# A change to a kernel

A Trainium2 kernel in raw Bass. Each change is traced through the code before it is run; then its result is given, and at the end why.

## The inputs

From the reference program:

~~~python
D_MODEL = 1024
BATCH = 1
SEQ = 512
DEPTH = 2
N_A = DEPTH // 2
N_B = DEPTH - N_A
HEAD_DIM = 64
MEM_LEN = 256
N_MEM_HEADS = 4
MEM_WIDTH = N_MEM_HEADS * HEAD_DIM
MIX_WIDTH = D_MODEL - MEM_WIDTH
CONV_CH = MIX_WIDTH
CONV_WIDTH = 31
N_FOX_HEADS = MIX_WIDTH // HEAD_DIM
D_FF = 2816
FFN_CONV_WIDTH = 3
BLOCK_Q = 128
RMS_EPS = 1e-6
LN_EPS = 1e-5
ROPE_THETA = 10000.0
N_SB_HEADS = D_MODEL // (2 * HEAD_DIM)
N_DSA_HEADS = D_MODEL // (2 * HEAD_DIM)
N_IDX_HEADS = 4
IDX_DIM = 64
DSA_TOPK_MAX = 256
N_DIFF_HEADS = D_MODEL // (2 * HEAD_DIM)
DIFF_DIM = HEAD_DIM
D_FF_2 = ((-(-8 * D_MODEL // 3)) + 255) // 256 * 256
SB_W = N_SB_HEADS * HEAD_DIM
DSA_W = N_DSA_HEADS * HEAD_DIM
EVEN_SPLITS = (SB_W, SB_W, SB_W, DSA_W, HEAD_DIM, HEAD_DIM, N_IDX_HEADS * IDX_DIM, IDX_DIM, N_IDX_HEADS)
EVEN_IN = sum(EVEN_SPLITS)
EVEN_OUT = SB_W + DSA_W
DIFF_W = N_DIFF_HEADS * 2 * DIFF_DIM
N_EVEN = (DEPTH + 1) // 2
N_ODD = DEPTH // 2
ALPHA = (2 * DEPTH) ** 0.25
def setup_inputs(seed=0):
    out = dict(first_inputs(seed))
    for name, value in second_inputs(seed + 1).items():
        if name != "x":
            out[name + "_2"] = value
    return out
def setup_inputs(seed=0):
    import zlib
    import numpy as np
    out = dict(_drawn_inputs(seed))
    spreads = {}
    factors = {'b_glu': 3.468,
     'ln_b': 3.742,
     'g_kv': 2.741,
     'g_mem': 8.0,
     'b_mod_2': 4.014,
     'lam_q1_2': 6.522,
     'lam_k1_2': 5.073,
     'lam_q2_2': 4.9,
     'lam_k2_2': 8.0,
     'subln_g_2': 22.841,
     'b_dw_f': 3.641}
    for name, (base, spread) in spreads.items():
        noise = np.random.default_rng([zlib.crc32(name.encode()), seed]).standard_normal(out[name].shape)
        drawn = base * np.exp(spread * noise) if base else spread * noise
        out[name] = jnp.asarray(drawn.astype(out[name].dtype))
    for name, factor in factors.items():
        out[name] = (out[name] * factor).astype(out[name].dtype)
    return out
~~~

## The kernel

This version passes the check below. Parts that the changes do not touch are left out, as marked.

~~~python
import itertools
import math
from contextlib import ExitStack
import concourse.bass as bass
from concourse import mybir
F32 = mybir.dt.float32
F32R = mybir.dt.float32r
B16 = mybir.dt.bfloat16
I32 = mybir.dt.int32
ACT = mybir.ActivationFunctionType
ALU = mybir.AluOpType
AX = mybir.AxisListType
P = 128
# ... lines 14 to 16 left out
QT = SEQ // P
# ... lines 18 to 26 left out
RING = 6
OUT_BANK = 7
# ... lines 29 to 38 left out
STRIP = 256
# ... lines 40 to 50 left out
def build(nc, a, out):
    ctx = ExitStack()
    with ctx:
# ... lines 54 to 65 left out
        before = sb("before", [P, P])
# ... lines 67 to 83 left out
        eps_rms, eps_ln = small[:, 0:1], small[:, 1:2]
# ... lines 85 to 177 left out
        with ExitStack() as main:
            difQ = sb("difQ", [P, 8, SEQ], F32, main)
            difK = sb("difK", [P, 8, SEQ], F32, main)
            difV = sb("difV", [P, QT, D], F32, main)
            pick_mean = sb("pick_mean", [P, 8, 32], F32, main)
# ... lines 183 to 192 left out
        ps = ctx.enter_context(nc.psum_tensor("ps", [P, 8, SEQ], F32))
        angle = probsT[:, :, :, :].rearrange("p a b n -> p (a b) n")
        ff_tmp = tmpB[:, 2:4, :]
        def col(name, k):
            k = k + row_of[name]
            return cols[:, k:k + 1] if isinstance(k, int) else cols[:, bass.ds(k, 1)]
# ... lines 199 to 228 left out
        bank_read = [Signal("bank_read%d" % b, "pool") for b in range(RING)]
# ... lines 230 to 233 left out
        scaled, normed, gate_ready = Signal("scaled", "dve"), Signal("normed", "dve"), Signal("gate_ready", "dve")
        heads_taken, rows_in = Signal("heads_taken", "act"), Signal("rows_in", "pe")
        summed, sums_in, turned_heads = Signal("summed", "pe"), Signal("sums_in", "pe"), Signal("turned_heads", "pe")
        logits_in, turned_in, value_in = Signal("logits_in", "pe"), Signal("turned_in", "pe"), Signal("value_in", "pe")
# ... lines 238 to 246 left out
        squares, roots, highs = Signal("squares", "act"), Signal("roots", "act"), Signal("highs", "act")
# ... lines 248 to 253 left out
        sums_added, acc_ready, inverted = Signal("sums_added", "dve"), Signal("acc_ready", "dve"), Signal("inverted", "dve")
# ... lines 255 to 365 left out
        class Run:
# ... lines 367 to 389 left out
            def multiply_gated(self, pe, pair, srcH, srcL, gate):
# ... lines 391 to 394 left out
                def high(tile, k):
                    dst, operands = into[tile]
                    pe.matmul(dst, *operands(wH, srcH, k), start=(k == order[0]), stop=False)
# ... lines 398 to 400 left out
                def low(tile, k):
                    dst, operands = into[tile]
                    return pe.matmul(dst, *operands(wH, srcL, k), start=False, stop=(k == order[-1]))
# ... lines 404 to 474 left out
        class Gate:
# ... lines 476 to 478 left out
            def high(self, pe, k):
                if 0 <= k - self.first < self.tiles:
                    pe.wait_ge(self.signal_high.sem, self.high0 + k - self.first + 1)
            def low(self, pe, k):
                if 0 <= k - self.first < self.tiles:
                    pe.wait_ge(self.signal_low.sem, self.low0 + k - self.first + 1)
# ... lines 485 to 819 left out
        class TakeFF(Take):
# ... lines 821 to 832 left out
            def bias(self, s, f):
# ... lines 834 to 858 left out
            def low(self, dve, s):
                dve.wait_ge(ff_high.sem, self.gate.high0 + s + 1)
                dve.tensor_tensor(gL[:, s, :], ff_tmp[:, s % 2, :], gH[:, s, :].bitcast(F32), ALU.subtract).then_inc(ff_low.sem, 1)
            def vector(self, dve):
# ... lines 863 to 865 left out
                for s in range(self.count + 1):
                    u, v = s % 2, (s - 1) % 2
                    if s < self.count:
# ... lines 869 to 871 left out
                        for tile in st.tiles:
                            dve.wait_ge(tile_done.sem, tile.done)
                            last = dve.tensor_tensor(ff_up[:, 2 * u + tile.f, :], ps[:, tile.bank, :], rstd[:, :], ALU.mult)
                            last.then_inc(bank_read[tile.bank].sem, 1)
# ... lines 876 to 901 left out
            def vector_plain(self, dve):
                for s, st in self.numbered():
# ... lines 904 to 907 left out
                    dve.sem_inc(bank_read[gate_in.bank].sem, 1)
                    dve.tensor_tensor(ff_tmp[:, s % 2, :], ps[:, value.bank, :], tmpB[:, s % 2, :], ALU.mult).then_inc(ff_prod.sem, 1)
                    dve.drain().then_inc(bank_read[value.bank].sem, 1)
# ... lines 911 to 923 left out
        def sum_quarters(pe, bank, weight, src, start, stop):
            for g in range(QT):
                last = pe.matmul(ps[GROUP * g:GROUP * g + GROUP, bank, 0:P], weight[:, 0:GROUP], src[:, g * P:g * P + P], start=start, stop=stop)
            return last
        def spread_quarters(pe, bank, src, row=0):
            for g in range(QT):
                r = GROUP * g + row
                last = pe.matmul(ps[:, bank, g * P:g * P + P], ident[:, r:r + 1].broadcast_to([P, P]), src, start=True, stop=True)
            return last
        def keep_busy(pe, bank, count):
            for _ in range(count):
                pe.matmul(ps[:, bank, 0:P], ident[:, :], ident[:, :], start=True, stop=True)
# ... lines 936 to 943 left out
        class LateRoot(Parts):
# ... lines 945 to 955 left out
            def root(self, act):
                fetch_root(act)
                act.wait_ge(summed.sem, self.summed0 + 1)
                act.activation(rstd[:, :], ps[:, 7, :], ACT.Sqrt, bias=eps_rms).then_inc(roots.sem, 1)
                if self.columns:
                    act.wait_ge(summed.sem, self.summed0 + 2)
                    act.activation(rstd_col, ps[:, 6, 0:QT], ACT.Sqrt, bias=eps_rms).then_inc(roots.sem, 1)
            def invert(self, dve):
                dve.wait_ge(roots.sem, self.root0 + 1)
                dve.reciprocal(rstd[:, :], rstd[:, :])
                if self.columns:
                    dve.wait_ge(roots.sem, self.root0 + 2)
                    dve.reciprocal(rstd_col, rstd_col)
                dve.drain().then_inc(inverted.sem, 1)
        class NormParts(Parts):
# ... lines 971 to 981 left out
            def tensor(self, pe):
# ... lines 983 to 988 left out
                if self.bname:
                    for tile in last:
                        pe.wait_ge(bank_read[tile.bank].sem, tile.read)
                        done = sum_quarters(pe, 6, mean_of, xT[:, KD - 2 + tile.f, :], False, tile.f == 1)
                    done.then_inc(summed.sem, 1)
                for tile in last:
                    pe.wait_ge(squares.sem, self.take.square0 + KD - 1 + tile.f)
                    done = sum_quarters(pe, 7, mean_of, tmpA[:, tile.slot, :], False, tile.f == 1)
                done.then_inc(summed.sem, 1)
                if self.bname:
                    pe.wait_ge(means.sem, self.mean0 + 1)
                    pe.wait_ge(squares.sem, self.square0 + 1)
                    spread_quarters(pe, 6, quarter_mean).then_inc(spread_out.sem, 1)
                pe.wait_ge(bank_read[self.following.bank].sem, self.following.free)
                keep_busy(pe, self.following.bank, 4 if self.bname else 6)
                if self.bname:
                    pe.wait_ge(roots.sem, self.root0 + 1)
                else:
                    pe.wait_ge(inverted.sem, self.inverted0 + 1)
                spread_quarters(pe, 7, quarter_inv).then_inc(spread_out.sem, 1)
            def scalar(self, act):
                act.wait_ge(summed.sem, self.summed0 + 1)
                if self.bname:
                    act.activation(quarter_mean, ps[:, 6, 0:P], ACT.Copy).then_inc(means.sem, 1)
                    act.activation(quarter_square, ps[:, 6, 0:P], ACT.Square).then_inc(squares.sem, 1)
                    act.wait_ge(inverted.sem, self.inverted0 + 1)
                    act.activation(quarter_inv, quarter_std, ACT.Sqrt).then_inc(roots.sem, 1)
                else:
                    act.activation(quarter_std, ps[:, 7, 0:P], ACT.Sqrt, bias=eps_rms).then_inc(roots.sem, 1)
                for k in range(KD):
                    act.wait_ge(parts.sem, self.part0 + k + 1)
                    if self.modulated:
                        to_shift = shift_col[:, k:k + 1] if self.bname else mod[:, self.shift + k:self.shift + k + 1]
                        to_scale = mod_plus[:, self.scale + k:self.scale + k + 1]
                        act.activation(hH[:, k, :], xT[:, k, :], ACT.Identity, bias=to_shift, scale=to_scale).then_inc(highs.sem, 1)
                        act.wait_ge(lows.sem, self.gate.low0 + k - 3)
                        act.activation(tmpA[:, k % 4, :], xT[:, k, :], ACT.Identity, bias=to_shift, scale=to_scale).then_inc(plains.sem, 1)
# ... lines 1026 to 1037 left out
            def low(self, dve, k):
                if self.modulated:
                    dve.wait_ge(plains.sem, self.plain0 + k + 1)
                    dve.tensor_tensor(hL[:, k, :], tmpA[:, k % 4, :], hH[:, k, :].bitcast(F32), ALU.subtract).then_inc(lows.sem, 1)
            def vector(self, dve):
                if self.bname:
# ... lines 1044 to 1049 left out
                    dve.wait_ge(squares.sem, self.square0 + 1)
# ... lines 1051 to 1055 left out
                    dve.reciprocal(quarter_std, quarter_var).then_inc(inverted.sem, 1)
                    dve.wait_ge(spread_out.sem, self.spread0 + 1)
                    self.centre(dve, 0)
                else:
                    dve.wait_ge(roots.sem, self.root0 + 1)
                    dve.reciprocal(quarter_inv, quarter_std).then_inc(inverted.sem, 1)
# ... lines 1062 to 1142 left out
        class Pair:
            def __init__(self, q, k, values, out, ready, keys=SEQ, masked=True, row=None, blend=False, folded=False):
# ... lines 1145 to 1147 left out
                self.heads = 1 if blend else 2
        class PairGate:
# ... lines 1150 to 1152 left out
            def high(self, pe, k):
                if k in self.order:
                    pe.wait_ge(highs.sem, self.high0 + self.order.index(k) + 1)
            def low(self, pe, k):
                if k in self.order:
                    pe.wait_ge(lows.sem, self.low0 + self.order.index(k) + 1)
        class Gates(Parts):
            def __init__(self, *gates):
                self.gates, self.gate = gates, self
            def high(self, pe, k):
                for g in self.gates:
                    g.high(pe, k)
            def low(self, pe, k):
                for g in self.gates:
# ... lines 1167 to 1175 stand in the diff
                n = len(self.units)
                self.deep, self.outs, self.first_use = n if deep is None else deep, outs or [OUT_BANK] * len(pairs), dict(first_use)
                self.banks = [(sets if t < self.deep else deep_sets)[t % len(sets if t < self.deep else deep_sets)] for t in range(n)]
                self.buffers = list(sets) + [b for b in deep_sets or () if b not in sets]
                lags = [1 if t >= self.deep else 0 for t in range(n)]
                self.slots = n + 3 + lags[-1]
                self.scaled_at, self.turned_at, self.valued_at, self.taken_at = [[[t for t in range(n) if t + later + lags[t] == s]
                                                                                  for s in range(self.slots + 2)] for later in (0, 1, 2, 3)]
                self.logits0, self.max0, self.exp0 = logits_in.reserve(2 * n), max_in.reserve(2 * n), exp_in.reserve(2 * n)
                self.scaled0, self.turned0, self.tact0 = scaled.reserve(n), turned_in.reserve(2 * n), turned_act.reserve(2 * n)
                self.value0 = value_in.reserve(n)
                self.gate = PairGate(pairs) if norm is None else norm.attach(pairs)
                self.taken0 = heads_taken.reserve(len(pairs)) if norm else 0
                self.before = [(bank_read[b], bank_read[b].count) for first in sets for b in (first, first + 1) if b < RING]
                self.last_split, self.last_fill = last_split, fill[-1].strips[-1].tiles[-1] if fill else None
                self.late = late
                self.late_takes = len(set(self.outs)) > 1 and self.norm is None
                self.plan(pace)
            def plan(self, pace):
# ... lines 1195 to 1200 left out
                upto = pace or self.slots
# ... lines 1202 to 1216 left out
            def bank(self, t):
                return self.banks[t]
# ... lines 1219 to 1225 left out
            def logits(self, pe, t):
# ... lines 1227 to 1231 left out
                if not used:
                    for signal, count in self.first_use.get(bank, ()):
                        pe.wait_ge(signal.sem, count)
# ... lines 1235 to 1248 left out
            def turn(self, pe, t):
                n, pair, qt = self.units[t]
                pe.wait_ge(scaled.sem, self.scaled0 + t + 1)
                for hh in range(pair.heads):
                    for k in range(self.seen(t) // P):
                        mm = pe.transpose(ps[:, self.bank(t) + hh, k * P:k * P + P], self.prob(t, hh)[:, k * P:k * P + P], ident[:, :])
                    if t >= self.deep:
                        mm.then_inc(turned_in.sem, 2 // pair.heads)
                if t < self.deep:
                    mm.then_inc(turned_in.sem, 2)
            def value(self, pe, t):
                n, pair, qt = self.units[t]
                pe.wait_ge(turned_act.sem, self.tact0 + 2 * t + 2)
                if t == 0 and self.values_ready:
                    self.values_ready(pe)
                if qt == 0:
                    used = [e for e in range(n) if self.outs[e] == self.outs[n]]
                    if not used:
                        for signal, count in self.first_use.get(self.outs[n], ()):
                            pe.wait_ge(signal.sem, count)
                    elif self.norm is None:
# ... lines 1270 to 1275 stand in the diff
                        lo, rows = (0, P) if pair.blend else (hh * DH, DH)
                        mm = pe.matmul(self.out(n)[lo:lo + rows, qt * P:qt * P + P], pair.values(k, hh),
                                       self.turns[:, t % 2, hh, k * P:k * P + P], start=(k == 0), stop=(k == blocks - 1))
                mm.then_inc(value_in.sem, 1)
            def filling(self, pe):
                for run in self.fill:
                    for st in run.strips:
                        for tile in st.tiles:
                            yield from run.tile_steps(pe, tile, *self.source)
            def tensor(self, pe):
                for signal, count in self.before:
                    pe.wait_ge(signal.sem, count)
# ... lines 1288 to 1303 stand in the diff
                        self.value(pe, t)
                    for _ in range(self.steps[s] - half):
                        next(fill)
                    if self.norm:
                        self.norm.tensor_slot(pe, s)
                    if self.beside:
                        self.beside.tensor_slot(pe, s)
                if self.outs[-2] != OUT_BANK:
                    if self.norm is None:
                        pe.wait_ge(lows.sem, self.gate.low0 + len(self.pairs) - 1)
                    else:
                        pe.wait_ge(heads_taken.sem, self.taken0 + len(self.pairs) - 1)
                if self.beside:
                    self.beside.tensor_rest(pe)
            def copy_turned(self, act, t):
                heads, seen, bank = self.units[t][1].heads, self.seen(t), self.bank(t)
                step = 1 if t >= self.deep else heads
                act.wait_ge(value_in.sem, self.value0 + t - 1)
                for hh in range(0, heads, step):
                    act.wait_ge(turned_in.sem, self.turned0 + 2 * t + 2 * (hh + step) // heads)
                    act.activation(self.turns[:, t % 2, hh:hh + step, 0:seen], ps[:, bank + hh:bank + hh + step, 0:seen], ACT.Copy
                                   ).then_inc(turned_act.sem, 2 * step // heads)
            def scalar(self, act):
                units = len(self.units)
                for s in range(self.slots + 1):
                    done = [self.units[t][0] for t in self.taken_at[s] if self.units[t][2] == QT - 1]
# ... lines 1330 to 1335 left out
                    if s < units:
                        n, pair, qt = self.units[s]
                        seen, bank = self.seen(s), self.bank(s)
                        for hh in range(2):
# ... lines 1340 to 1342 left out
                            act.activation(to, ps[:, bank + hh, 0:seen] if pair.row is None else to, ACT.Exp, bias=neg_max[:, c:c + 1],
                                           scale=1.0 if pair.row is None else -1.0, accum_out=row_sum[:, c:c + 1]).then_inc(exp_in.sem, 1)
# ... lines 1345 to 1358 left out
                    if self.late:
                        self.late.scalar_slot(act, s)
# ... lines 1361 to 1364 left out
            def scale(self, dve, t):
                n, pair, qt = self.units[t]
# ... lines 1367 to 1378 left out
                    dve.tensor_scalar(first, first, inv[:, 0:1], None, ALU.mult)
                    dve.tensor_scalar(second, second, inv[:, 1:2], None, ALU.mult).then_inc(scaled.sem, 1)
            def vector(self, dve):
                units = len(self.units)
                for s in range(self.slots + 1):
                    if s < units:
                        n, pair, qt = self.units[s]
                        seen, bank = self.seen(s), self.bank(s)
                        for hh in range(2):
                            c = self.mine(s) + hh
                            m = neg_max[:, c:c + 1]
                            dve.wait_ge(logits_in.sem, self.logits0 + 2 * s + hh + 1)
                            if pair.row is None:
                                dve.tensor_reduce(m, ps[:, bank + hh, 0:seen], AX.X, ALU.max, negate=True).then_inc(max_in.sem, 1)
                            else:
                                row = chosen[:, qt, 0:seen] if pair.row == "chosen" else pair.row(dve, hh, qt)[:, 0:seen]
                                dve.tensor_tensor_reduce(out=self.prob(s, hh)[:, 0:seen], in0=ps[:, bank + hh, 0:seen], in1=row, scale=-1.0,
                                                         scalar=-LOWEST, op0=ALU.add, op1=ALU.min, accum_out=m).then_inc(max_in.sem, 1)
                    for t in self.scaled_at[s]:
                        if t >= self.deep:
                            self.scale(dve, t)
                    if not self.late_takes:
                        for t in self.taken_at[s]:
                            if self.units[t][2] == QT - 1:
                                self.take_vector(dve, self.units[t][0])
# ... lines 1404 to 1407 left out
                    for tile in self.copies[s - 1] if s else ():
                        if tile is tile.strip.tiles[-1] and (tile is not self.last_fill or self.last_split is None):
                            split_low(dve, tile.strip.n + 2)
                    if self.last_split and s == self.last_split[1]:
                        split_low(dve, self.last_fill.strip.n + 2)
                    for t in self.scaled_at[s]:
                        if t < self.deep:
                            self.scale(dve, t)
                    if self.late_takes and s:
                        for t in self.taken_at[s - 1]:
                            if self.units[t][2] == QT - 1:
                                self.take_vector(dve, self.units[t][0])
                    if self.norm:
                        self.norm.vector_slot(dve, s)
                    if self.late:
                        self.late.vector_slot(dve, s)
# ... lines 1424 to 1427 left out
            def take_scalar(self, act, n):
                act.wait_ge(value_in.sem, self.value0 + QT * n + QT)
                if self.norm is None:
# ... lines 1431 to 1433 left out
            def take_vector(self, dve, n):
                if self.norm is None:
# ... lines 1436 to 1438 left out
        class NormGate(PairGate):
            def __init__(self, norm, pairs):
                super().__init__(pairs)
                self.norm = norm
            def high(self, pe, k):
                if k == 0:
                    pe.wait_ge(normed.sem, self.norm.normed0 + HeadNorm.FIRST)
# ... lines 1446 to 1523 stand in the diff
                    dve.memset(pick_mean[:, :, :], 0.0)
# ... lines 1525 to 1545 stand in the diff
            def load(self, pool):
                pool.wait_ge(gate_ready.sem, self.forget.ready0 + 1)
                pool.dma_start(gate_kept, gate[0:FOX, :]).then_inc(gate_stored, 16)
                pool.wait_ge(gate_stored, 16)
                for p in range(FOX // 2):
                    if p >= 2:
                        pool.wait_ge(max_in.sem, self.mixed.max0 + 8 * (self.first + p - 1))
# ... lines 1553 to 1555 left out
        class Tokens:
            def __init__(self, tiles, arrived, first):
                self.tiles, self.arrived, self.first = tiles, arrived, first
                self.root0, self.normed0 = roots.reserve(len(tiles)), normed.reserve(len(tiles))
            def statistics(self, act, junk):
                for t, (src, to) in enumerate(self.tiles):
# ... lines 1562 to 1565 left out
                    act.activation(tok_std[:, c:c + 1], tok_sum[:, c:c + 1], ACT.Sqrt, bias=eps_rms, scale=1.0 / D).then_inc(roots.sem, 1)
            def scale(self, dve):
                for t, (src, to) in enumerate(self.tiles):
                    c = self.first + t
                    dve.wait_ge(roots.sem, self.root0 + t + 1)
                    dve.reciprocal(tok_inv[:, c:c + 1], tok_std[:, c:c + 1])
                    dve.drain()
                    dve.tensor_scalar(to, src, tok_inv[:, c:c + 1], None, ALU.mult).then_inc(normed.sem, 1)
        GAINS = 2 * KD
        class TokenGate:
# ... lines 1576 to 1579 left out
            def turn(self, pe, k):
                if k == 0:
                    pe.wait_ge(normed.sem, self.tokens.normed0 + QT)
# ... lines 1583 to 1587 left out
            def high(self, pe, k):
                if k == 0:
                    self.turn(pe, 0)
                if k == KD - 2:
                    self.between(pe)
                if k + 1 < KD:
                    self.turn(pe, k + 1)
                pe.wait_ge(highs.sem, self.high0 + k + 1)
            def low(self, pe, k):
                pe.wait_ge(lows.sem, self.low0 + k + 1)
            def take_high(self, act, k):
                act.wait_ge(turned_heads.sem, self.turned0 + k + 1)
                act.activation(hH[:, k, :], ps[:, 6 + k % 2, :], ACT.Copy, scale=col("g_mix", k)).then_inc(highs.sem, 1)
# ... lines 1601 to 1604 left out
        class RawTurn:
# ... lines 1606 to 1608 left out
            def steps(self, pe):
                for k in range(KD):
                    pe.wait_ge(heads_taken.sem, self.taken0 + k - 1)
# ... lines 1612 to 1615 left out
            def take(self, act, k):
                act.wait_ge(turned_heads.sem, self.turned0 + k + 1)
                act.activation(xT[:, k, :], ps[:, 6 + k % 2, :], ACT.Copy).then_inc(heads_taken.sem, 1)
        class MemTurn:
# ... lines 1620 to 1623 left out
            def steps(self, pe):
                pe.wait_ge(normed.sem, self.tokens.normed0 + 2)
                pe.wait_ge(heads_taken.sem, self.raw_turn.taken0 + KD)
# ... lines 1627 to 1646 left out
        class Modulation:
# ... lines 1648 to 1675 left out
            def form(self, pe, p):
                pe.wait_ge(mod_summed.sem, self.summed0 + p + 1)
                pe.wait_ge(mod_taken.sem, self.taken0 + p)
# ... lines 1679 to 1695 left out
            def settle(self, pe, p):
                pe.wait_ge(mod_taken.sem, self.taken0 + p + 1)
            def bias(self, dve):
                dve.wait_ge(mod_taken.sem, self.taken0 + MOD_PARTS)
# ... lines 1700 to 1746 left out
        class Conv:
# ... lines 1748 to 1768 left out
            def bank(self, j):
                return 7 - (j - self.BY_PE[0]) % 2
# ... lines 1771 to 1798 left out
            def begin(self, act, j, glu):
                if j in self.BY_PE:
                    act.wait_ge(taps_summed.sem, self.summed0 + 2 * (j - self.BY_PE[0]) + 2)
                    act.activation(conv_y[:, j, :], ps[:, self.bank(j), :], ACT.Identity, bias=col("b_dw_a", j)).then_inc(conv_begun.sem, 1)
# ... lines 1803 to 1822 left out
        class ConvNorm(Parts):
# ... lines 1824 to 1837 left out
            def square(self, act, j):
                act.wait_ge(convolved.sem, self.conv.done0 + j + 1)
                act.wait_ge(summed.sem, self.summed0 + j - 3)
                act.activation(tmpA[:, j % 4, :], conv_y[:, j, :], ACT.Square).then_inc(squares.sem, 1)
# ... lines 1842 to 1844 left out
            def sum_squares(self, pe, j):
                pe.wait_ge(squares.sem, self.square0 + j + 1)
                self.add_quarters(pe, P, tmpA[:, j % 4, :], j == 0, j == NCONV - 1).then_inc(summed.sem, 1)
            def spread_mean(self, pe):
                pe.wait_ge(self.free[0][0].sem, self.free[0][1])
                pe.wait_ge(means.sem, self.mean0 + 1)
                pe.wait_ge(squares.sem, self.square0 + NCONV + 1)
                spread_quarters(pe, 0, quarter_mean).then_inc(spread_out.sem, 1)
            def spread_root(self, pe):
                pe.wait_ge(self.free[1][0].sem, self.free[1][1])
                pe.wait_ge(roots.sem, self.root0 + 1)
                spread_quarters(pe, 1, quarter_inv).then_inc(spread_out.sem, 1)
            def scalar_means(self, act):
                act.wait_ge(summed.sem, self.summed0 + NCONV)
                act.activation(quarter_square, ps[:, self.SUMS, 0:P], ACT.Square, scale=self.WIDTH).then_inc(squares.sem, 1)
                act.activation(quarter_mean, ps[:, self.SUMS, 0:P], ACT.Copy, scale=self.WIDTH).then_inc(means.sem, 1)
            def scalar(self, act):
                act.wait_ge(inverted.sem, self.inverted0 + 1)
                act.activation(quarter_inv, quarter_std, ACT.Sqrt).then_inc(roots.sem, 1)
                for k in range(NCONV):
                    act.wait_ge(parts.sem, self.part0 + k + 1)
                    act.activation(gH[:, k, :], conv_y[:, k, :], ACT.Silu, bias=col("ln_b", k)).then_inc(highs.sem, 1)
                    act.wait_ge(lows.sem, self.gate.low0 + k - 3)
                    act.activation(tmpB[:, k % 4, :], conv_y[:, k, :], ACT.Silu, bias=col("ln_b", k)).then_inc(plains.sem, 1)
# ... lines 1869 to 1871 left out
            def low(self, dve, k):
                dve.wait_ge(plains.sem, self.plain0 + k + 1)
                dve.tensor_tensor(gL[:, k, :], tmpB[:, k % 4, :], gH[:, k, :].bitcast(F32), ALU.subtract).then_inc(lows.sem, 1)
# ... lines 1875 to 1898 left out
        class ConvGate(Parts):
            def __init__(self, norm, pairs):
                self.norm, self.pairs, self.gate = norm, pairs, self
            def high(self, pe, k):
                if k >= NCONV:
                    if k == NCONV + 1:
                        self.norm.spread_mean(pe)
                    self.pairs.high(pe, k)
                else:
                    self.norm.gate.high(pe, k)
            def low(self, pe, k):
                if k == NCONV:
                    self.norm.spread_root(pe)
                (self.pairs if k >= NCONV else self.norm.gate).low(pe, k)
# ... lines 1913 to 2221 left out
        class Stick(Stage):
            apart = False
            FIRST = {0: 0, 1: 512, 3: 896, 2: 1024}
            PAIRS = 4
# ... lines 2226 to 2235 left out
            def bank(self, i):
                return 7 - i % 2
# ... lines 2238 to 2275 left out
            def values(self, pe, i):
                pe.wait_ge(stick_wt.sem, self.wt0 + 4 * i + 3)
                if i == 0:
                    self.taken(pe, self.runs[2])
                    pe.wait_ge(relus.sem, self.choose.relu0 + len(self.choose.units))
# ... lines 2281 to 2340 left out
        class Output(Stage):
# ... lines 2342 to 2353 left out
            def load(self, pool, mixed):
                pool.wait_ge(value_in.sem, mixed.value0 + len(mixed.units))
# ... lines 2356 to 2360 left out
            def turn(self, pe, n):
                h, t = n // QT, n % QT
                bank, tile = self.blocks[n]
                if tile is not None:
                    pe.wait_ge(bank_read[bank].sem, tile.read)
# ... lines 2366 to 2373 left out
            def tensor(self, pe):
# ... lines 2375 to 2379 left out
                pe.wait_ge(bank_read[self.last_tile.bank].sem, self.last_tile.read)
                sum_quarters(pe, self.MEANS, mean_of, xT[:, KD - 1, :], False, True).then_inc(summed.sem, 1)
                pe.wait_ge(weighted.sem, take.weighted0 + 4)
                self.turn(pe, 0)
                pe.wait_ge(squares.sem, take.square0 + KD)
                sum_quarters(pe, self.STATS, mean_of, tmpA[:, self.last_tile.slot, :], False, True).then_inc(summed.sem, 1)
                for n in range(1, 4):
                    self.turn(pe, n)
                pe.wait_ge(roots.sem, self.root0 + 1)
# ... lines 2389 to 2395 left out
                for n in range(4, KD):
                    if n == KD - 2:
                        pe.wait_ge(means.sem, self.mean0 + 1)
                    if n == KD - 1:
                        pe.wait_ge(inverted.sem, self.inverse0 + 1)
                    self.turn(pe, n)
                    self.correct(pe, n)
            def scalar(self, act):
                act.wait_ge(summed.sem, self.summed0 + 1)
                act.activation(quarter_square, ps[:, self.MEANS, 0:P], ACT.Square).then_inc(squares.sem, 1)
                act.activation(quarter_mean, ps[:, self.MEANS, 0:P], ACT.Copy, scale=row_marks[:, 0:1]).then_inc(means.sem, 1)
                act.wait_ge(variance_in.sem, self.variance0 + 1)
                act.activation(quarter_std, quarter_var, ACT.Sqrt).then_inc(roots.sem, 1)
                act.wait_ge(inverted.sem, self.inverse0 + 1)
# ... lines 2410 to 2414 left out
            def vector(self, dve):
                mixed = accq[:, P:2 * P]
                dve.wait_ge(squares.sem, self.square0 + 1)
# ... lines 2418 to 2422 left out
                dve.wait_ge(roots.sem, self.root0 + 1)
# ... lines 2424 to 2432 left out
                dve.drain().then_inc(inverted.sem, 1)
# ... lines 2434 to 2469 left out
        opening.norm = ConvNorm(opening.conv)
        mem_mixed.before.append((conv_begun, opening.conv.begun0 + NCONV))
        heads = (gH, gL)
        modulation = Modulation()
        def conv_ff(l, residual, last, aside=None):
# ... lines 2475 to 2480 left out
        last = TakeResidual(then="split")
# ... lines 2482 to 2496 left out
        rest = Run("A", 5, KD, lambda s: strip_of(w_b if order[s][0] == "q" else w, order[s][1] * STRIP),
# ... lines 2498 to 2514 left out
        mixed = Mixed([mem_pair(q_mem1[:, p, :], 1, p, 6 + p, made(ahead, 0, p)) for p in range(2)] + [fox_pair(p) for p in range(6)],
                      (3, 5), (rest,), pace=22, values_ready=fox_values_ready, deep=24, deep_sets=(0, 3, 5),
                      outs=[2, OUT_BANK] * 4, first_use={b: [(bank_read[e], bank_read[e].count) for e in late]
                                                         for b, late in ((0, (0, 1)), (2, (2,)))},
                      last_split=(23, 24), late=forget.take)
# ... lines 2520 to 2523 left out
        last = TakeResidual(then="squares")
# ... lines 2525 to 2553 left out
        mixed = Mixed([sparse_pair(p) for p in range(4)], (1, 3, 5), values_ready=sparse_values_ready, deep=0, deep_sets=(1, 3, 5),
                      outs=[0, OUT_BANK, 0, OUT_BANK], first_use={5: [(lows, stick.gate.low0 + stick.PAIRS)]})
        mixed.before.append((stick_wt, stick.wt0 + 4 * stick.PAIRS))
        residual, last = TakeResidual(modulate(0, 2), "sums"), TakeResidual(modulate(0, 5), "sums")
        Products(Gates(stick.gate, mixed.gate), Run("A", 4, KD, plain(a["w_out_even_2"][0]), residual), source=heads)
# ... lines 2559 to 2562 left out
        def dif_take(first):
            return TakeRope(lambda s, f: (difK if f else difQ)[:, first + s, :], lambda f: 1.0 if f else SCALE)
# ... lines 2565 to 2568 left out
        rest = Run("A", 6, KD, strip_pairs(2), dif_take(2))
# ... lines 2570 to 2577 left out
        def dif_pair(p):
            run, s = (ahead, p) if p < 2 else (rest, p - 2)
            return Pair(difQ[:, p, :], difK[:, p, :], lambda k, hh: difV[:, k, p * P:p * P + P], p,
                        both(made(run, s, 0), made(run, s, 1)), row=dif_row(p), blend=True, folded=True)
        def dif_values_ready(pe):
# ... lines 2583 to 2590 stand in the diff
        Products(Gates(mixed.gate), Run("A", 4, KD, plain(a["w_out_odd_2"][0]), residual, lead=3), source=heads)
        gated_ff(1, residual, last)
        output = Output(last)
        vector_loads, first_vector_loads = [], []
        for name, v in vectors:
# ... lines 2596 to 2620 left out
        def _(pool):
# ... lines 2622 to 2653 left out
            pool.wait_ge(value_in.sem, fox_mixed.value0 + len(fox_mixed.units))
            pool.wait_ge(max_in.sem, fox_mixed.max0 + 2 * len(fox_mixed.units))
# ... lines 2656 to 2708 left out
~~~

## The check

Each version is built for the chip and then run in the instruction-level simulator with its race detector on. The run must end, and the outputs must be finite and agree with the reference within bounds. A version can fail by a data race, a semaphore race, a deadlock, NaN or inf, wrong values, a read of memory that it has not written, or a refusal by the build. The simulator fills memory that was never written with NaN and refuses most reads of bytes that still belong to an earlier tile. The race detector takes semaphore waits and drains, with what follows from them, as order. Queue order serves between TensorE's matmuls and transposes, except in the row-tile case below; on another engine it does not order a compute instruction's write after an earlier compute instruction's read, whatever the distance. It also counts as data races, when nothing orders them, two engines on one PSUM bank and 32-partition quadrant, reads included; two matmuls from different row tiles of one tiling mode into one bank and quadrant; and two Pool instructions in which different Q7 cores both read or both write the same 16 partitions, the cores being counted from each operand's start partition. A wait on an engine's compute instruction covers its earlier compute instructions. Most reads of SBUF or PSUM bytes last written under another tensor's name are refused, padding included.

## Change 1, to the kernel above

~~~diff
--- before.py
+++ after.py
@@ -1167,9 +1167,8 @@
                     g.low(pe, k)
         class Mixed(Stage):
             def __init__(self, pairs, sets, fill=(), pace=None, values_ready=None, apart=False, source=(hH, hL), norm=None, beside=None, probs=tmpB, turns=probsT,
-                         busy=(), busy_bank=0, deep=None, deep_sets=None, outs=None, first_use=(), last_split=None, late=None):
+                         deep=None, deep_sets=None, outs=None, first_use=(), last_split=None, late=None):
                 super().__init__()
-                self.busy, self.busy_bank = dict(busy), busy_bank
                 self.pairs, self.sets, self.fill, self.apart, self.source = pairs, sets, fill, apart, source
                 self.values_ready, self.norm, self.beside, self.probs, self.turns = values_ready, norm, beside, probs, turns
                 self.units = [(n, pair, qt) for n, pair in enumerate(pairs) for qt in range(QT)]
@@ -1270,6 +1269,8 @@
                         pe.wait_ge(lows.sem, self.gate.low0 + used[-1] + 1)
                     else:
                         pe.wait_ge(heads_taken.sem, self.taken0 + used[-1] + 1)
+                    if self.norm is not None:
+                        self.norm.rows_gone(pe, n)
                 blocks = self.seen(t) // P
                 for k in range(blocks):
                     for hh in range(pair.heads):
@@ -1288,16 +1289,10 @@
                 fill, units = self.filling(pe), len(self.units)
                 for s in range(self.slots):
                     half = -(-self.steps[s] // 2)
-                    logits_wait, turns_wait = self.busy.get(s, (0, 0))
-                    if s in self.busy and self.norm:
-                        signal, count = self.norm.free[1]
-                        pe.wait_ge(signal.sem, count)
-                    keep_busy(pe, self.busy_bank, logits_wait)
                     if s < units:
                         self.logits(pe, s)
                     for _ in range(half):
                         next(fill)
-                    keep_busy(pe, self.busy_bank, turns_wait)
                     for t in self.turned_at[s]:
                         self.turn(pe, t)
                     for t in self.valued_at[s]:
@@ -1446,78 +1441,75 @@
                 if k == 1:
                     self.norm.mean(pe, 1)
                 if k == HeadNorm.FIRST:
-                    self.norm.spread(pe, HeadNorm.FIRST)
+                    for n in self.norm.heads[1]:
+                        self.norm.spread(pe, n)
                 super().high(pe, k)
         class HeadNorm:
-            FIRST, SPREAD, LOWS = 6, 5, 3
+            FIRST, MEAN, SPREAD, LOW, LAST = 5, 22, (25, 26, 27, 28, 29), (30, 31, 32, 33, 34), 35
+            MEAN_BANK, ROWS_BANK = (2, 6), (2, 2, OUT_BANK, OUT_BANK, OUT_BANK, 4, 5, OUT_BANK)
+            AFTER_HEAD, BEFORE_HEAD = {2: 5}, {6: 2, 7: 5}
             def attach(self, pairs):
                 n = len(pairs)
                 self.square0, self.mean0, self.root0 = squares.reserve(n), summed.reserve(2), roots.reserve(2)
                 self.inverse0, self.spread0, self.normed0 = inverted.reserve(2), rows_in.reserve(n), normed.reserve(n)
                 self.taken0 = heads_taken.count
                 self.heads = [range(0, self.FIRST), range(self.FIRST, n)]
-                self.units = QT * n
-                self.free = [(bank_read[b], bank_read[b].count) for b in range(2)]
                 self.gate = NormGate(self, pairs)
                 return self.gate
-            def bank(self, n):
-                return 0 if n < self.FIRST else 13 - n
             def quarters(self, batch):
                 return (acc, accq)[batch][:, 0:P]
             def mean(self, pe, batch):
-                if batch == 0:
-                    for signal, count in self.free:
-                        pe.wait_ge(signal.sem, count)
                 heads = self.heads[batch]
                 for n in heads:
                     pe.wait_ge(squares.sem, self.square0 + n + 1)
-                    last = sum_quarters(pe, (0, 6)[batch], pick_mean[:, n, :], difK[:, n, :], n == heads[0], n == heads[-1])
+                    last = sum_quarters(pe, self.MEAN_BANK[batch], pick_mean[:, n, :], difK[:, n, :], n == heads[0], n == heads[-1])
                 last.then_inc(summed.sem, 1)
-            def spread(self, pe, first):
-                for n in (first,) if first < self.FIRST else (first, first + 1):
-                    batch = 0 if n < self.FIRST else 1
-                    pe.wait_ge(inverted.sem, self.inverse0 + batch + 1)
-                    pe.wait_ge(normed.sem, self.normed0 + (n if n < self.FIRST else n - 1))
-                    spread_quarters(pe, self.bank(n), self.quarters(batch), n).then_inc(rows_in.sem, 1)
+            def spread(self, pe, n):
+                pe.wait_ge(inverted.sem, self.inverse0 + (0 if n < self.FIRST else 1) + 1)
+                if n < self.FIRST:
+                    pe.wait_ge(normed.sem, self.normed0 + n)
+                if n in self.AFTER_HEAD:
+                    pe.wait_ge(heads_taken.sem, self.taken0 + self.AFTER_HEAD[n] + 1)
+                spread_quarters(pe, self.ROWS_BANK[n], self.quarters(0 if n < self.FIRST else 1), n).then_inc(rows_in.sem, 1)
+            def rows_gone(self, pe, n):
+                if n in self.BEFORE_HEAD:
+                    pe.wait_ge(normed.sem, self.normed0 + self.BEFORE_HEAD[n])
             def tensor_slot(self, pe, s):
-                after = s - QT * self.FIRST
-                if after == 2:
+                if s == self.MEAN:
                     self.mean(pe, 0)
-                if 0 <= after - self.SPREAD < self.FIRST:
-                    self.spread(pe, after - self.SPREAD)
+                if s in self.SPREAD:
+                    self.spread(pe, self.SPREAD.index(s))
             def take_scalar(self, act, n, product):
                 act.activation(difQ[:, n, :], product, ACT.Copy).then_inc(heads_taken.sem, 1)
                 act.drain()
                 act.activation(difK[:, n, :], difQ[:, n, :], ACT.Square).then_inc(squares.sem, 1)
             def root(self, act, batch):
                 act.wait_ge(summed.sem, self.mean0 + batch + 1)
-                act.activation(self.quarters(batch), ps[:, (0, 6)[batch], 0:P], ACT.Sqrt, bias=eps_ln).then_inc(roots.sem, 1)
+                act.activation(self.quarters(batch), ps[:, self.MEAN_BANK[batch], 0:P], ACT.Sqrt, bias=eps_ln).then_inc(roots.sem, 1)
             def high(self, act, n):
                 act.wait_ge(normed.sem, self.normed0 + n + 1)
                 act.activation(gH[:, n, :], difK[:, n, :], ACT.Copy).then_inc(highs.sem, 1)
             def scalar_slot(self, act, s):
-                after = s - QT * self.FIRST
-                if after == 3:
+                if s == self.MEAN + 1:
                     self.root(act, 0)
-                if 0 <= after - self.SPREAD < self.FIRST:
-                    self.high(act, after - self.SPREAD)
-                if after == 11:
+                if s in self.SPREAD:
+                    self.high(act, self.SPREAD.index(s))
+                if s == self.LAST:
                     self.root(act, 1)
-                    self.high(act, 6)
-                    self.high(act, 7)
+                    for n in self.heads[1]:
+                        self.high(act, n)
             def invert(self, dve, batch):
                 dve.wait_ge(roots.sem, self.root0 + batch + 1)
                 dve.reciprocal(self.quarters(batch), self.quarters(batch)).then_inc(inverted.sem, 1)
             def normalise(self, dve, n):
                 dve.wait_ge(heads_taken.sem, self.taken0 + n + 1)
                 dve.wait_ge(rows_in.sem, self.spread0 + n + 1)
-                dve.scalar_tensor_tensor(difK[:, n, :], difQ[:, n, :], col("subln", 0), ps[:, self.bank(n), :], ALU.mult, ALU.mult
+                dve.scalar_tensor_tensor(difK[:, n, :], difQ[:, n, :], col("subln", 0), ps[:, self.ROWS_BANK[n], :], ALU.mult, ALU.mult
                                          ).then_inc(normed.sem, 1)
             def low(self, dve, n):
                 dve.wait_ge(highs.sem, self.gate.high0 + n + 1)
                 dve.tensor_tensor(gL[:, n, :], difK[:, n, :], gH[:, n, :].bitcast(F32), ALU.subtract).then_inc(lows.sem, 1)
             def vector_slot(self, dve, s):
-                after = s - QT * self.FIRST
                 if s == 0:
                     g = col("subln", 0)
                     dve.tensor_scalar(g, g, 1.0 - LAMBDA_INIT, None, ALU.mult)
@@ -1525,21 +1517,18 @@
                     dve.drain()
                     for n in range(8):
                         dve.memset(pick_mean[:, n, n:n + 1], 1.0 / P)
-                if after == 4:
+                if s == self.MEAN + 2:
                     self.invert(dve, 0)
-                n = after - self.SPREAD
-                if 0 <= n < self.FIRST:
-                    self.normalise(dve, n)
-                if 0 < n <= self.LOWS:
-                    self.low(dve, n - 1)
-                if after == 11:
-                    for n in range(self.LOWS, self.FIRST):
+                if s in self.SPREAD:
+                    self.normalise(dve, self.SPREAD.index(s))
+                if s in self.LOW:
+                    self.low(dve, self.LOW.index(s))
+                if s == self.LAST:
+                    self.invert(dve, 1)
+                    for n in self.heads[1]:
+                        self.normalise(dve, n)
+                    for n in self.heads[1]:
                         self.low(dve, n)
-                    self.invert(dve, 1)
-                    self.normalise(dve, 6)
-                    self.normalise(dve, 7)
-                    self.low(dve, 6)
-                    self.low(dve, 7)
         class GateRows:
             def __init__(self, forget, mixed, first):
                 self.forget, self.mixed, self.first = forget, mixed, first
@@ -2583,8 +2572,9 @@
             for st in dif_values.strips:
                 for tile in st.tiles:
                     dif_values.take.ready(pe, tile)
-        mixed = Mixed([dif_pair(p) for p in range(8)], (3, 5), (rest,), pace=24, values_ready=dif_values_ready, norm=HeadNorm(), busy={**{s: (3, 2) for s in range(26, 32)}, 32: (0, 8)}, busy_bank=1,
-                      outs=[2, OUT_BANK] * 4, first_use={2: [(bank_read[2], bank_read[2].count)]}, last_split=(35, 35))
+        mixed = Mixed([dif_pair(p) for p in range(8)], (3, 5), (rest,), pace=24, values_ready=dif_values_ready, norm=HeadNorm(), deep=24, deep_sets=(3, 5, 0),
+                      outs=[2, OUT_BANK] * 4, first_use={b: [(bank_read[e], bank_read[e].count) for e in late] for b, late in ((0, (0, 1)), (2, (2,)))},
+                      last_split=(35, 35))
         use_banks(*range(RING))
         dif_mixed = mixed
         residual, last = TakeResidual(modulate(1, 2), "sums"), TakeLast(modulate(1, 5), ("ln_ffn_g", KD))
~~~

### Trace

1. Hunks in order.
 - `Mixed.__init__`: the `busy` and `busy_bank` arguments go.
 - `value`: `self.norm.rows_gone(pe, n)` is added before a head that reuses an output bank.
 - `tensor`: the `keep_busy` fillers and the `norm.free[1]` wait go.
 - `NormGate.high`: heads 5, 6 and 7 are spread at k = 5 instead of heads 6 and 7 separately.
 - `HeadNorm`: batches become 0..4 and 5..7. The first mean is in bank 2 at slot 22, its rows in banks 2, 2, 7, 7, 7 at slots 25..29, and the last rows in banks 4, 5, 7. Lows of the first batch are in slots 30..34 and the tail stays at slot 35.
 - Call: `deep=24, deep_sets=(3, 5, 0)`, plus `first_use` for bank 0.

2. Unit schedule. There are 8 pairs and QT = 4, so 32 units. Units 0..23 alternate sets 3 and 5; units 24..31 take 3, 5, 0, 3, 5, 0, 3, 5, each with its next bank. The lag is 1 from unit 24, so `slots` = 32 + 3 + 1 = 36. Unit 23 is turned at slot 24, valued at 25 and taken at 26. Unit 24 is turned at 26, valued at 27 and taken at 28. Unit 31 is turned at 33, valued at 34 and taken at 35.

3. Does a deep unit overwrite a set still in use? Unit 24 follows unit 22 in bank 3, and 25 follows 23 in bank 5, both at the old distance. Unit 27 follows 24, which is turned at slot 26, again one slot before. The exact wait in `logits` is left out, so it cannot be quoted here. The turn count is consistent: with `pair.heads` 1 a deep turn adds `2 // pair.heads` = 2, and `copy_turned` waits for 2t + 2 and adds 2.

4. First use of banks 0 and 1. Unit 26 is their first unit, at slot 26. `for signal, count in self.first_use.get(bank, ())` waits for `bank_read[0]` and `bank_read[1]`. The fill has pace 24, and the removed code waited for bank 1 at the same slot 26. The counts are taken after `rest` is built, as before for bank 2. Which slot copies the last fill tile is left out, but head 7 needs its keys at slot 28, so that copy cannot be as late as `last_split`'s 35.

5. Removed waits. `mean` lost its waits on `free` for banks 0 and 1, but no longer writes there. `keep_busy` lost its bank 1 writes along with its wait. Neither leaves an access behind.

6. First mean in bank 2 at slot 22. Head 4 (units 16..19) wrote bank 2 last, at slot 21. `pe.wait_ge(squares.sem, self.square0 + n + 1)` up to n = 4 comes after `take_scalar` has read head 4's product and drained. Head 5 writes bank 7 at slots 22..25. Head 6 does not reach bank 2 until slot 27, so bank 2 is idle in between. ScalarE reads the mean at slot 23 and VectorE inverts it at slot 24.

7. Spreads 0 and 1. At slot 25 TensorE waits for `inverted`, which follows the ScalarE root that read bank 2. `normalise(0)` reads bank 2; at slot 26 spread 1 waits for `normed0 + 1`. Unit 24's value at slot 27 opens head 6 in bank 2: it waits for heads 0, 2 and 4 to be taken, then `rows_gone` waits for `normed0 + 2`. Both row reads are therefore done.

8. Spreads 2, 3 and 4. Bank 7 held head 5. `AFTER_HEAD` maps 2 to 5, so spread 2 at slot 27 waits for `heads_taken` of head 5, which ScalarE gives at slot 26. Spreads 3 and 4 wait for 3 and 4 normalised heads. Head 7 opens bank 7 at slot 31 behind `BEFORE_HEAD[7]` = 5, that is heads 0..4 all read. Each wait is placed on the right index.

9. Cycle in the steady part? VectorE's slot 25 end waits for TensorE's slot 25 end, whose value of unit 23 needs ScalarE copies, not the end of VectorE's slot. TensorE slot 26 needs `scaled` of unit 24, done in VectorE slot 25 before `vector_slot`. ScalarE's `high(0)` waits for `normalise(0)`, which needs nothing later from ScalarE. Slots 27, 28 and 29 repeat this.

10. Cycle at the tail? TensorE leaves `Mixed` after its slot 35, waiting for seven heads taken. In the gate, k = 0 needs `normed0 + 5`, met in slot 29; k = 1 runs `mean(pe, 1)` after squares of 5..7, given by ScalarE through slot 35. Then ScalarE `root(act, 1)` and VectorE `invert(dve, 1)` follow. Highs and lows for k = 0..4 were given by slots 29 and 34, so TensorE reaches k = 5. It issues three spreads without needing `normed`, after which `normalise`, `high` and `low` proceed. Nothing returns to an earlier waiter.

11. Mean bank 6 and rows in 4, 5 and 7. Unit 31's second logits used bank 6 and were read by VectorE before `scaled`, then `turn`. Bank 5's turned block was copied before unit 31's value. Bank 4 was unit 30's second logits, also read earlier. Head 7's product in bank 7 was read before its square, which precedes `inverted`. The older reads are all ordered.

12. Can a product accumulator be open in bank 4 or 5 at k = 5? The Trainium skill's PSUM page says a first matmul clears the written-bits of a bank over the quadrants it writes, so an open group there would lose its sum. `use_banks(*range(RING))` appears to restart the ring for the output run. How many tiles the gated group holds, and what `lead=3` sets, is left out. `ConvNorm` spreads into banks 0 and 1 inside its gate, which suggests a gated group leaves two ring banks free; a group on 0..3 would leave 4 and 5. Later tiles in 4 and 5 come after gate k = 7, hence after `highs` of head 7 and the row reads.

13. Data. `normalise` overwrites `difK[:, n, :]` only after the mean that read it, through `inverted`. Rows of the other batch hold a zero mean, so their root is of `eps_ln` and finite; `spread_quarters` selects row n only. `acc` and `accq` are each written by the root before any spread.

14. Third probability buffer. `buffers` becomes [3, 5, 0]; the forget-gate call also has three with the default `probs`, and its printed call passes no larger buffer. Whether rope scratch or the difference rows share that space is left out.

15. Weighing. The riskiest new access is the spread into banks 4 and 5 inside the output gate, followed by the third probability buffer. The printed lines order both row banks against heads: `rows_gone` closes bank 2 and `AFTER_HEAD` closes bank 7. The forecast is that the check passes; an open accumulator in bank 4 or 5, giving a race or wrong values, is the main remaining doubt.

Verdict before the run: it passes the check (chance of passing: 70 in 100).

### Result

The version failed with a data race.

~~~text
PsumBankConflict: PSUM bank conflict (core 0): PE WRITE(ps) and the earlier Activation READ(ps) both use PSUM bank 2, partitions 0-31, and nothing orders them: the earlier instruction is Activation instruction #1217 and engine PE is only synchronized with Activation instructions through #1216.
Prior Instruction I-16873 : ACT Activation wait:S[value_in]>=92 out=[dt.float32@difQ_set+2048:[[4096, 128], [1, 512]]] in=[dt.float32@ps_set+1024:[[4096, 128], [1, 512]], 0, 1, 0] func=ActivationFunctionType.Copy  update:S[heads_taken]++1
Current Instruction I-11933 :  PE Matmult wait:S[squares]>=74 out=[dt.float32@ps_set+1024:[[4096, 32], [1, 128]]] in=[dt.float32@difK_set:[[4096, 128], [1, 128]], dt.float32@pick_mean_set:[[256, 128], [1, 32]]] start_tensor_calc=True stop_tensor_calc=False tile_size=(128, 32) tile_position=(0, 0) 
~~~

## Trying a fix

Step 6 misplaces the wait. The write is `mean(pe, 0)`'s first matmul: it reads `difK` and `pick_mean` at offset 0, head 0, and waits for `squares` 74, thus `square0 + 1`. The read is `take_scalar`'s Copy of bank 2 into `difQ` at 2048 = 4 × 512, head 4. Head 4's last value is issued at slot 21 and taken at slot 22, where `MEAN` now stands. The wait for head 4's square precedes only the fifth head's sums; four heads' sums can overwrite bank 2 before that. `MEAN_BANK` set it off: the old mean had bank 0. A repair must make the first write wait for head 4's read. Waiting once for the batch's last square does so, since that square follows the Copy on ScalarE. Batch 1 shares the loop.

~~~diff
--- before.py
+++ after.py
@@ -1461,6 +1461,6 @@
             def mean(self, pe, batch):
                 heads = self.heads[batch]
+                pe.wait_ge(squares.sem, self.square0 + heads[-1] + 1)
                 for n in heads:
-                    pe.wait_ge(squares.sem, self.square0 + n + 1)
                     last = sum_quarters(pe, self.MEAN_BANK[batch], pick_mean[:, n, :], difK[:, n, :], n == heads[0], n == heads[-1])
                 last.then_inc(summed.sem, 1)
~~~

The wait for `square0 + 5` now precedes every write of batch 0 to bank 2, so head 4's Copy is ordered first. `mean` already had to reach that count before it finished, so the move asks for no new event and should add no deadlock; batch 1 likewise. Counts and space stay the same. The remaining doubt is a hidden fault in the third probability buffer or in rows in banks 4 and 5 inside the output gate. Chance of passing: 77 in 100.

The patched version failed with a data race.

~~~text
RaceCondition: Single-core race (core 0)
WRITE(tmpA) without proper synchronization with prior op READ(tmpA) which is DVE instruction #2007, but this WRITE is only synchronized with DVE instructions through #2006.
Prior Instruction I-21027 : DVE TensorTensor out=[dt.float32@difK_set+3584:[[4096, 128], [1, 512]]] in=[dt.float32@difK_set+3584:[[4096, 128], [1, 512]], dt.float32@tmpA_set:[[2048, 128], [1, 512]]] op=AluOpType.add  update:S[rotated]++1
[cut]
~~~

### A second try, on top of the first

The bank 2 conflict is gone; a fault it hid now shows. The read is VectorE's add into `difK` at 3584 = 7 × 512: the rotation of head 7, `rest`'s last strip, reading `tmpA` slot 0 and raising `rotated`. The message is cut before the writing instruction. Likely it is unit 26's `tensor_tensor_reduce`: `deep_sets=(3, 5, 0)` adds a third probability buffer, likely in `tmpA`, first used there. Its `logits_in` wait follows `first_use`'s `bank_read`, which likely covers only a product before the add. VectorE's queue does not order a write after a read. A repair must make VectorE finish the add before that write. A drain in the `row` branch, where the bank is outside `sets`, covers units 26 and 29.

~~~diff
--- before.py
+++ after.py
@@ -1387,4 +1387,6 @@
                                 dve.tensor_reduce(m, ps[:, bank + hh, 0:seen], AX.X, ALU.max, negate=True).then_inc(max_in.sem, 1)
                             else:
+                                if bank not in self.sets:
+                                    dve.drain()
                                 row = chosen[:, qt, 0:seen] if pair.row == "chosen" else pair.row(dve, hh, qt)[:, 0:seen]
                                 dve.tensor_tensor_reduce(out=self.prob(s, hh)[:, 0:seen], in0=ps[:, bank + hh, 0:seen], in1=row, scale=-1.0,
~~~

The drain makes VectorE's earlier reads of `tmpA`, the rotation's add included, precede the third buffer's first write. It raises no semaphore and waits for no other engine, so counts and the deadlock argument stand. Unit 29's reuse is ordered by unit 26's `turn` and the later `logits_in`. The `(1, 3, 5)` call has no bank outside `sets`. Doubt remains over the cut writer and over rows in banks 4 and 5. Chance of passing: 73 in 100.

The patched version passed the check.

The pass confirms that the two patches together suffice; the drain was not tested alone, nor was the patched version run on a chip. It does not confirm the guesses, which rest on left-out lines and a cut message, that the writer is unit 26's `tensor_tensor_reduce`, that the third buffer lies in `tmpA` and that `bank_read` stops at the product. The mean's wait cures the first fault. The drain orders more than needed: it stands inside `for hh in range(2)`, so in this call it runs four times, for both halves of units 26 and 29, although unit 29's reuse was already ordered. Bank 0 is outside `sets` in the forget-gate call too, so the drain also runs there if `fox_pair`, which is left out, gives its pairs a `row`.

## Why change 1 failed

A wait orders only the writes that stand after it, so in a loop the first write needs the wait for the bank's last reader. Before the change batch 0 wrote bank 0, which held no head's product, and the `free` waits covered its earlier tile readers.

The second rule is the check's: on any engine but TensorE, queue order does not put a compute instruction's write after an earlier compute instruction's read; a wait or a drain must. Before the change the buffers were only those of sets 3 and 5. The runs do not show whether this second race would harm a chip.

By the Trainium skill's PSUM page, a TensorE write and a ScalarE read on one bank and quadrant at the same time raise `PSUM_COLLISION` and can return wrong data. These matmuls also overwrite columns 0 to 127 of head 4's product. A chip run with that overlap would be harmed (not run).

The trace in hindsight. Step 6 went wrong. It quoted `pe.wait_ge(squares.sem, self.square0 + n + 1)`, said it ran "up to n = 4", and treated that last wait as if it stood before the loop. Tracing the first trip, n = 0, shows a wait on head 0's square only.

The same step called bank 2 idle after slot 21, counting TensorE's writes alone. `taken_at` puts head 4's read by ScalarE at 19 + 3 = 22, beside the mean.

Step 5 noted that `mean` no longer wrote bank 0, but did not ask what had kept the old bank safe. Step 15 then named banks 4 and 5 and the third buffer as riskiest. The spreads into banks 4 and 5 are unaltered in the patched version, which met no conflict there. The doubt of step 14 was worth following: with the mean mended, the next run failed on `tmpA`, and a drain before the third buffer's first write let the check pass. Where that buffer lies is in left-out lines, so step 14 could raise the question but not settle it.

Step 15's claim that the printed lines order both row banks against heads holds for the rows but not for the mean in bank 2. Step 1 also misread the old gate: `spread` with `(first, first + 1)` issued heads 6 and 7 together at k = 6, not separately, which has no bearing on the faults.

To carry over. When an accumulation moves into a PSUM bank that another engine still reads out, check that the wait before its first matmul covers that reader. A wait inside the loop for the last operand leaves the earlier writes unordered. When a change adds a buffer, look for the last reader of the space it takes, on the writing engine too.
